# A change to a kernel

A Trainium2 kernel in Tile. Each change is traced through the code before it is run; then its result is given, and at the end why.

## The inputs

From the reference program:

~~~python
D_MODEL = 1024
BATCH = 1
SEQ = 2048
DEPTH = 1
DN_HEADS = 8
DN_HEAD_DIM = 128
DN_WIDTH = DN_HEADS * DN_HEAD_DIM
DN_CONV = 3
DN_CHUNK = 64
HY_WIDTH = 1024
HY_CONV = 3
HY_POS_DIM = 33
HY_FILTER_HIDDEN = 64
HY_MIN_DECAY = 3.07
HY_MAX_DECAY = 15.35
NORM_EPS = 1e-6
IN_SIZES = (3 * DN_WIDTH, DN_WIDTH, 2 * DN_HEADS, 2 * DN_HEADS,
            3 * HY_WIDTH, HY_WIDTH, 2 * D_MODEL)
IN_WIDTH = 4 * DN_WIDTH + 4 * DN_HEADS + 4 * HY_WIDTH + 2 * D_MODEL
kernel_name = "hybrid_gdn_hyena_parallel_encoder"
_drawn_inputs = setup_inputs
def setup_inputs(seed: int = 0) -> dict:
    key = jax.random.key(seed)
    ks = jax.random.split(key, 24)
    f32 = jnp.float32
    nrm = lambda k, shape, scale: jax.random.normal(k, shape, f32) * scale
    Dp = DEPTH
    x = jax.random.normal(ks[0], (BATCH, SEQ, D_MODEL), f32)
    norm_in_w = 1.0 + nrm(ks[1], (Dp, D_MODEL), 0.02)
    w_in = nrm(ks[2], (Dp, D_MODEL, IN_WIDTH), D_MODEL ** -0.5)
    dn_conv_w = nrm(ks[3], (Dp, DN_CONV, 3 * DN_WIDTH), DN_CONV ** -0.5)
    dn_a_log = jnp.log(jax.random.uniform(ks[4], (Dp, 2, DN_HEADS), f32, 1.0, 16.0))
    dt = jnp.exp(jax.random.uniform(ks[5], (Dp, 2, DN_HEADS), f32, math.log(1e-3), math.log(1e-1)))
    dn_dt_bias = dt + jnp.log(-jnp.expm1(-dt))
    dn_norm_w = 1.0 + nrm(ks[6], (Dp, DN_HEAD_DIM), 0.02)
    hy_conv_w = nrm(ks[7], (Dp, HY_CONV, 3 * HY_WIDTH), HY_CONV ** -0.5)
    hy_w1 = nrm(ks[8], (Dp, HY_POS_DIM, HY_FILTER_HIDDEN), HY_POS_DIM ** -0.5)
    hy_b1 = nrm(ks[9], (Dp, HY_FILTER_HIDDEN), 0.02)
    hy_w2 = nrm(ks[10], (Dp, HY_FILTER_HIDDEN, HY_FILTER_HIDDEN), HY_FILTER_HIDDEN ** -0.5)
    hy_b2 = nrm(ks[11], (Dp, HY_FILTER_HIDDEN), 0.02)
    hy_w3 = nrm(ks[12], (Dp, HY_FILTER_HIDDEN, 2 * HY_WIDTH), 0.1 * HY_FILTER_HIDDEN ** -0.5)
    hy_freq = 1.0 + nrm(ks[13], (Dp, HY_FILTER_HIDDEN), 0.02)
    base_decay = jnp.log(jnp.linspace(HY_MIN_DECAY, HY_MAX_DECAY, HY_WIDTH, dtype=f32))
    hy_log_decay = jnp.tile(base_decay, 2)[None, :] + nrm(ks[14], (Dp, 2 * HY_WIDTH), 0.05)
    hy_bias = nrm(ks[15], (Dp, HY_WIDTH), 0.1)
    w_dn_out = nrm(ks[16], (Dp, DN_WIDTH, D_MODEL), DN_WIDTH ** -0.5)
    w_hy_out = nrm(ks[17], (Dp, HY_WIDTH, D_MODEL), HY_WIDTH ** -0.5)
    w_out = nrm(ks[18], (Dp, D_MODEL, D_MODEL), D_MODEL ** -0.5)
    norm_out_w = 1.0 + nrm(ks[19], (D_MODEL,), 0.02)
    return {"x": x, "norm_in_w": norm_in_w, "w_in": w_in, "dn_conv_w": dn_conv_w,
            "dn_a_log": dn_a_log, "dn_dt_bias": dn_dt_bias, "dn_norm_w": dn_norm_w,
            "hy_conv_w": hy_conv_w, "hy_w1": hy_w1, "hy_b1": hy_b1, "hy_w2": hy_w2,
            "hy_b2": hy_b2, "hy_w3": hy_w3, "hy_freq": hy_freq, "hy_log_decay": hy_log_decay,
            "hy_bias": hy_bias, "w_dn_out": w_dn_out, "w_hy_out": w_hy_out, "w_out": w_out,
            "norm_out_w": norm_out_w}
def setup_inputs(seed=0):
    import zlib
    import numpy as np
    out = dict(_drawn_inputs(seed))
    spreads = {}
    factors = {'norm_in_w': 3.9,
     'dn_norm_w': 64.0,
     'hy_b1': 7.012,
     'hy_b2': 6.454,
     'hy_freq': 8.0,
     'norm_out_w': 8.045,
     'dn_a_log': 3.807,
     'dn_dt_bias': 2.7}
    for name, (base, spread) in spreads.items():
        noise = np.random.default_rng([zlib.crc32(name.encode()), seed]).standard_normal(out[name].shape)
        drawn = base * np.exp(spread * noise) if base else spread * noise
        out[name] = __import__('jax').numpy.asarray(drawn.astype(out[name].dtype))
    for name, factor in factors.items():
        out[name] = (out[name] * factor).astype(out[name].dtype)
    return out
~~~

## The kernel

This version passes the check below. Parts that the changes do not touch are left out, as marked.

~~~python
import math
from contextlib import ExitStack
from functools import partial
import numpy as np
import concourse.bacc as _bacc
import concourse.bass as bass
import concourse.tile as _tile
from concourse import mybir
from concourse.bass_utils import run_bass_kernel_spmd as _run
F32 = mybir.dt.float32
F32R = mybir.dt.float32r
AF = mybir.ActivationFunctionType
ALU = mybir.AluOpType
AX = mybir.AxisListType
PSUM = bass.MemoryType.PSUM
DRAM = bass.MemoryType.DRAM
L = 2048
D = 1024
H = 8
# ... lines 20 to 27 stand in the diff
    h = ((u + 0x7FF + ((u >> 12) & 1)) & np.uint32(0xFFFFF000)).view(np.float32)
    return [h, v - h]
def _fft_consts():
# ... lines 31 to 44 left out
    mi = np.zeros((32, 2, 64, 64, 2))
# ... lines 46 to 102 left out
    w3 = g(hy_w3)[0]
# ... lines 104 to 125 left out
def many(g, n):
    for i, _ in enumerate(g):
        if i % n == n - 1:
            yield
def pace(g, n, m):
    k = 0
    for i, _ in enumerate(g):
# ... lines 133 to 135 left out
class Ring:
    def __init__(self, pool, n, shape, dt, name):
        self.t = [pool.tile(shape, dt, name=f"{name}{i}") for i in range(n)]
        self.i = 0
    def next(self):
        t = self.t[self.i % len(self.t)]
        self.i += 1
        return t
class K:
    def __init__(self, nc, tc, A, out):
        self.nc, self.tc, self.A, self.out = nc, tc, A, out
        self.filler = iter(())
        self.later = []
    def load(self, out, in_):
        self.nc.sync.dma_start(out=out, in_=in_)
    def store(self, out, in_):
        self.nc.sync.dma_start(out=out, in_=in_)
    def split(self, h, l, src, eng_h=None, eng_l=None):
        nc = self.nc
        if eng_h == "act":
            nc.scalar.activation(h, src, AF.Copy)
        else:
            (eng_h or nc.vector).tensor_copy(h, src)
        (eng_l or nc.gpsimd).tensor_tensor(l, src, h.bitcast(F32), op=ALU.subtract)
    def mm3(self, ps, ah, al, bh, bl, first=True, last=True):
        nc = self.nc
        nc.tensor.matmul(ps, lhsT=ah, rhs=bh, start=first, stop=False)
        nc.tensor.matmul(ps, lhsT=ah, rhs=bl, start=False, stop=False)
        nc.tensor.matmul(ps, lhsT=al, rhs=bh, start=False, stop=last)
    def consts(self, pool, dram):
        nc, A = self.nc, self.A
        t = pool.tile([128, 6, 128], F32, name="masks")
        self.load(t, A["masks"])
        self.ms = [t[:, 0], t[:, 2]]
# ... lines 170 to 175 stand in the diff
        nc = self.nc
        P, N = y.shape
        k = pool.tile([P, N], F32, name="rk", tag=f"rk{P}")
# ... lines 179 to 188 left out
    def filt_hidden(self, pp, hd_dram):
        nc, tc, A = self.nc, self.tc, self.A
        N = 256
        with tc.tile_pool(name="fh", bufs=1, side="right") as cp:
# ... lines 193 to 206 left out
            for ck in range(L * 2 // N + 1):
# ... lines 208 to 216 left out
                if prev is not None:
                    p2 = pp.tile([128, N], F32, name="p2", tag="fb")
                    nc.tensor.matmul(p2, lhsT=w2, rhs=prev, start=True, stop=True)
                    y2 = cp.tile([128, N], F32, name="y2")
# ... lines 221 to 224 left out
                    for d in range(2):
                        ps_, cs = slice(64 * d, 64 * d + 64), slice(32 * d, 32 * d + 32)
# ... lines 227 to 232 left out
    def filt_taps(self, pp, hd_dram, rk_dram):
        nc, tc, A = self.nc, self.tc, self.A
        N = 256
        with tc.tile_pool(name="ft", bufs=1, side="right") as cp:
# ... lines 237 to 242 left out
            self.split(fkh, fkl, fk)
            prev = None
            for i in range(4 * 32 + 1):
                if i < 4 * 32:
# ... lines 247 to 253 stand in the diff
                        self.split(w3h, w3l, w3)
                        ld = cp.tile([128, N], F32, name="ld")
                        for r in range(4):
                            self.load(ld[32 * r:32 * r + 32], A["ld"][r % 2:r % 2 + 1, cs].broadcast_to([32, N]))
                        nc.scalar.activation(ld, ld, AF.Exp)
                    hd = cp.tile([128, 128], F32, name="hd", bufs=2)
                    self.load(hd, hd_dram[:, 128 * p:128 * p + 128])
                    hh = cp.tile([128, 128], F32R, name="hh", bufs=2)
                    hl = cp.tile([128, 128], F32R, name="hl", bufs=2)
# ... lines 263 to 274 stand in the diff
                    fl = cp.tile([128, N], F32R, name="fl", bufs=2)
                    self.split(fh, fl, f)
                if prev is not None:
# ... lines 278 to 284 stand in the diff
                    prev = (p, cs, fh, fl)
                yield
    def filt_freq(self, pp, rk_dram, kf_dram):
# ... lines 288 to 301 stand in the diff
                    h = cp.tile([128, N], F32R, name="h")
                    l = cp.tile([128, N], F32R, name="l")
# ... lines 304 to 310 stand in the diff
                    self.store(kf_dram[qs, :, qcs], ev)
                if i < 4 * 32:
                    prev = (s, cs, m, h, l)
                yield
    def conv_freq(self, pp, ru_dram, kf_dram, r2_dram):
        nc, tc, A = self.nc, self.tc, self.A
        sl = lambda t: t.rearrange("a (b s) c -> (a b) s c", s=32)
        ru, r2 = sl(ru_dram), sl(r2_dram)
        lo, hi = slice(0, 64), slice(64, 128)
        with tc.tile_pool(name="cf", bufs=2) as cp:
            prev = None
            for i in range(65):
                if i < 64:
                    s, c = i // 2, i % 2
                    cs = slice(512 * c, 512 * c + 512)
                    T = lambda n, dt=F32, b=1: cp.tile([128, 512], dt, name=n, bufs=b)
# ... lines 327 to 329 left out
                    raw = T("raw", b=2)
# ... lines 331 to 336 left out
                    else:
                        nc.gpsimd.memset(kk[:, 1], 0.0)
                        self.load(kk[lo, 0], kf_dram[s, lo, cs])
                        self.load(kk[64:65, 0], kf_dram[s, 64:65, cs])
                        self.load(kk[65:128, 0], kf_dram[s, 1:64, cs])
                        self.load(kk[1:64, 1], kf_dram[s, 65:128, cs])
                        self.load(kk[65:128, 1], kf_dram[s, 65:128, cs])
                    h, l = T("h", F32R, 3), T("l", F32R, 3)
# ... lines 345 to 351 stand in the diff
                    nc.gpsimd.tensor_tensor(y2, y2, kk[:, 1], op=ALU.mult)
                    nc.gpsimd.tensor_tensor(y, y, y2, op=ALU.add)
                    yh, yl = T("h", F32R, 3), T("l", F32R, 3)
                    self.split(yh, yl, y, eng_h="act", eng_l=nc.vector)
                if prev is not None:
# ... lines 357 to 363 stand in the diff
                    prev = (s, cs, m, yh, yl)
                yield
    def conv_back(self, pp, r2_dram, xz_dram, yg_dram):
        nc, tc, A = self.nc, self.tc, self.A
        with tc.tile_pool(name="cb", bufs=1) as cp:
            fi = cp.tile([128, 64], F32, name="fi")
            self.load(fi, A["fi"])
            for cb in range(8):
                xz = cp.tile([128, L], F32, name="xz")
                self.load(xz, xz_dram[cb])
# ... lines 374 to 380 stand in the diff
                        nc.tensor.matmul(ps[:, j], lhsT=r[:, j], rhs=fi, start=True, stop=True)
                    nc.vector.tensor_tensor(v(y), ps.rearrange("p a (u n) -> p (a u) n", n=32), v(xz), op=ALU.mult)
                    if g == 3:
                        self.store(yg_dram[cb], y)
                    yield
    def prep_h(self, xp, pp, nw, q):
        nc, A = self.nc, self.A
        ts_ = slice(256 * q, 256 * q + 256)
        S = [128, 4, 256]
# ... lines 390 to 399 left out
        ps = pp.tile([128, 256], F32, name="ss")
# ... lines 401 to 403 left out
        nc.scalar.activation(rb, ps, AF.Sqrt, scale=1.0 / D, bias=self.eps)
        nc.vector.reciprocal(rb, rb)
        for i in range(2):
            ks = slice(4 * i, 4 * i + 4)
# ... lines 408 to 411 left out
    def start(self, sz_dram):
        tc, A = self.tc, self.A
        with tc.tile_pool(name="x", bufs=1, side="right") as xp, tc.tile_pool(name="xw", bufs=4, side="right") as wp, \
                tc.tile_pool(name="xpp", bufs=2, space=PSUM) as pp, tc.tile_pool(name="xpj", bufs=3, space=PSUM) as pj:
# ... lines 416 to 418 left out
            for q in range(4):
# ... lines 420 to 423 left out
                if q < 2:
                    w.append(self.load_w(wp, A["wb"][24 + 2 * q + 1]))
                if q:
                    for h in range(4):
                        self.z_out(xp, h, q - 1, self.proj(pj, w[h], q - 1), sz_dram)
            for h in range(4):
# ... lines 430 to 447 stand in the diff
        ts_ = slice(512 * q, 512 * q + 512)
        for k in range(8):
            self.mm3(ps, w[0][:, k], w[1][:, k], self.hh[:, k, ts_], self.hl[:, k, ts_], k == 0, k == 7)
            if k in (2, 5, 7):
                next(self.filler, None)
# ... lines 453 to 459 left out
        nc.scalar.activation(out, ps, AF.Copy, scale=cw[:, 1:2])
# ... lines 461 to 472 left out
    def quarters(self, wp, pp, pool, src, cw, tag, done, w=None):
# ... lines 474 to 485 left out
    def hyena_in(self, wp, pp, tp, ru_dram, xz_dram):
        nc, tc, A = self.nc, self.tc, self.A
        cw = self.chy
        with tc.tile_pool(name="hy", bufs=1) as hp:
# ... lines 490 to 518 left out
                    pt = tp.tile([128, 4, 128], F32, name="pt")
# ... lines 520 to 524 left out
                    pt = tp.tile([128, 4, 128], F32, name="pt")
                    for j in range(4):
                        nc.tensor.matmul(pt[:, j], lhsT=fau[:, j % 2], rhs=ut[g // 2][:, 2 * (g % 2) + j // 2], start=True, stop=True)
                    ev = hp.tile([128, 4, 128], F32, name="ev", bufs=2)
# ... lines 529 to 557 left out
    def gates_in(self, pp, tp):
        nc, tc, A = self.nc, self.tc, self.A
        with tc.tile_pool(name="ba", bufs=2, side="right") as dp:
            raw = dp.tile([128, 8, 32], F32, name="baw", bufs=1)
# ... lines 562 to 567 left out
            for q in range(4):
                ps = pp.tile([64, 512], F32, name="pjb", tag="pj")
                for k in range(8):
                    for i, h in enumerate((self.hh, self.hl)):
# ... lines 572 to 574 left out
                bt = dp.tile([64, 512], F32, name="bt")
                nc.scalar.activation(bt, ps, AF.Copy)
# ... lines 577 to 588 stand in the diff
        with tc.tile_pool(name="di", bufs=2) as dp:
            def sums(h, j, sq, q):
                ps = tp.tile([128, 4], F32, name="pss", tag="pt")
                for c in range(4):
                    nc.tensor.matmul(ps[:, c:c + 1], lhsT=sq[:, 128 * c:128 * c + 128], rhs=self.ones[:, 0:1], start=True, stop=True)
# ... lines 594 to 596 left out
            def turn(h, r, q):
# ... lines 598 to 600 left out
                v = dp.tile([128, 4, 128], F32, name="sq")
                nc.vector.tensor_tensor(v, ps, self.kn[:, h, 4 * q:4 * q + 4].rearrange("p (a b) -> p a b", b=1).broadcast_to([128, 4, 128]), op=ALU.mult)
                put(h, 1, q, v)
                if q == 3:
                    ready(h)
# ... lines 606 to 615 stand in the diff
                put(h, (2, 0)[j], q, r.rearrange("p (c t) -> p c t", c=4))
                sq = dp.tile([128, 512], F32, name="sq")
                nc.gpsimd.tensor_tensor(sq, r, r, op=ALU.mult)
                self.later.append(partial(sums, h, j, sq, q))
            for h in range(H):
# ... lines 621 to 628 left out
    def gates_out(self, wp, pp, gt_dram):
        nc, tc, A = self.nc, self.tc, self.A
        with tc.tile_pool(name="go", bufs=2) as dp:
            for b in range(16):
                w = self.load_w(wp, A["wb"][64 + b])
                for q in range(4):
                    ps = self.proj(pp, w, q)
                    th = dp.tile([128, 512], F32, name="th")
                    nc.scalar.activation(th, ps, AF.Tanh, scale=0.5)
                    self.store(gt_dram[b, :, 512 * q:512 * q + 512], th)
    def gates_small(self, dp, pba):
        nc, A = self.nc, self.A
        V = nc.vector
        S = [128, NCH, 16]
# ... lines 643 to 647 left out
        nc.scalar.activation(e, e, AF.Exp, scale=-1.0)
# ... lines 649 to 652 left out
        V.tensor_tensor(self.beta, m, r, op=ALU.mult)
# ... lines 654 to 661 left out
        nc.scalar.activation(e, e, AF.Exp, scale=-1.0)
# ... lines 663 to 676 left out
        nc, A = self.nc, self.A
# ... lines 678 to 686 left out
    def delta_scalars(self, pool):
        S = [128, NCH, 16]
        self.mhalf = pool.tile([128, NCH], F32, name="mhalf")
# ... lines 690 to 696 stand in the diff
    def key_scalars(self, pool, h, j):
        nc = self.nc
        s = self.ss[:, j, h]
        nc.vector.tensor_scalar(s, s, EPS, None, op0=ALU.add)
# ... lines 701 to 703 left out
        rk = pool.tile([128, NCH], F32, name="rk")
        nc.vector.reciprocal(rk, s)
# ... lines 706 to 712 stand in the diff
        for g in range(4):
            cs = slice(4 * g, 4 * g + 4)
            col = lambda t, d: t[:, cs, 8 * d + h:8 * d + h + 1].broadcast_to(S4)
            kq, pk = [], []
            for n, i in (("ka", 0), ("qa", 2)):
                t = P.tile(S4, F32, name=n)
                self.load(t, kvq[h][cs, :, i].rearrange("c p t -> p c t"))
                kq.append(t)
            yield
            for r, n in enumerate("ab"):
                t = pp.tile(S4, F32, name="pk" + n, tag="f" + n)
                for j in range(4):
# ... lines 725 to 731 stand in the diff
                nc.tensor.matmul(pd, lhsT=self.ms[d], rhs=gm, start=True, stop=True)
                e = gm
                nc.scalar.activation(e, pd, AF.Exp)
                o = P.tile(S4, F32, name="co")
                nc.gpsimd.tensor_tensor(o, e, col(self.an, d), op=ALU.mult)
# ... lines 737 to 758 stand in the diff
            n = 31 - j
            t = P.tile([128, 240], F32, name="tm")
            tv = t[:, :n * j].rearrange("p (a b) -> p a b", b=j)
            nc.vector.tensor_tensor(tv, x[:, j + 1:, j:j + 1].broadcast_to([128, n, j]),
                                    x[:, j:j + 1, :j].broadcast_to([128, n, j]), op=ALU.mult)
            nc.vector.tensor_tensor(x[:, j + 1:, :j], x[:, j + 1:, :j], tv, op=ALU.add)
            if j % 3 == 0:
                yield
        nc.gpsimd.affine_select(x, x, pattern=[[1, 32], [-1, 32]], compare_op=ALU.is_gt, fill=0.0,
                                base=0, channel_multiplier=0)
# ... lines 769 to 847 stand in the diff
            for d in range(2):
                h, c = at(n, d)
                a = P.tile([128, 3, 128], F32, name=f"kvq{d}", bufs=3)
                self.load(a, kvq[h][c])
                b = P.tile([128, 2, 128], F32, name=f"ep{d}", bufs=3)
# ... lines 853 to 862 left out
        def finish(h, g, o, msq):
            cs = slice(4 * g, 4 * g + 4)
# ... lines 865 to 871 left out
            ps = pp.tile([128, 4, 128], F32, name="tr", tag="tr")
# ... lines 873 to 952 left out
        for _ in fin:
            pass
    def evac(self, o, i):
        self.ne = getattr(self, "ne", 0) + 1
        if self.ne % 2:
            self.nc.scalar.activation(o, i, AF.Copy)
        else:
# ... lines 960 to 970 stand in the diff
        N = ts_.stop - ts_.start
        r = []
        for cb in range(8):
            f = rp.tile([128, N], F32, name="rf", bufs=2)
            self.load(f, src[cb, :, ts_])
# ... lines 976 to 980 left out
    def dn_out(self, w, pp, og_dram, gt_dram, mh_dram):
        nc, tc = self.nc, self.tc
        with tc.tile_pool(name="ro", bufs=2) as rp:
            yield
            for q in range(4):
                ts_ = slice(512 * q, 512 * q + 512)
                r = self.rows(rp, og_dram, ts_, 10)
                for b in range(8):
                    gt = rp.tile([128, 512], F32, name="gt")
# ... lines 990 to 997 stand in the diff
            for _ in self.filler:
                pass
    def hy_out(self, wy, wo, pp, yg_dram, gt_dram, mh_dram):
        nc, tc, A = self.nc, self.tc, self.A
        N = 256
        with tc.tile_pool(name="rh", bufs=2) as rp:
            nw = rp.tile([128, D], F32, name="now", bufs=1)
            self.load(nw, A["nout"].broadcast_to([128, D]))
            def last(t, mh, ml):
                ts_ = slice(128 * t, 128 * t + 128)
                os_ = slice(128 * (t % 2), 128 * (t % 2) + 128)
                x = rp.tile([128, D], F32, name="x")
                self.load(x, A["x"][ts_])
                sq = rp.tile([128, 2], F32, name="sq")
                for c in range(2):
# ... lines 1013 to 1020 stand in the diff
                r = rp.tile([128, 1], F32, name="r")
                nc.vector.tensor_tensor(r, sq[:, 0:1], sq[:, 1:2], op=ALU.add)
                nc.scalar.activation(r, r, AF.Sqrt, scale=1.0 / D, bias=self.eps)
# ... lines 1024 to 1027 left out
            for e in range(L // N + 1):
                if e < L // N:
                    ts_ = slice(N * e, N * e + N)
                    r = self.rows(rp, yg_dram, ts_, 10)
                    mh = rp.tile([128, 8, N], F32R, name="mh")
                    ml = rp.tile([128, 8, N], F32R, name="ml")
                    for b in range(8):
                        gt = rp.tile([128, N], F32, name="gt")
                        self.load(gt, gt_dram[b, :, ts_])
                        ex = rp.tile([128, N], F32, name="ex")
# ... lines 1038 to 1044 stand in the diff
                if prev:
                    for t in range(2):
                        last(2 * (e - 1) + t, *prev)
                prev = (mh, ml)
    def run(self):
        nc, tc, A = self.nc, self.tc, self.A
        with tc.tile_pool(name="dr", bufs=1, space=DRAM) as dr, tc.tile_pool(name="c", bufs=1) as cp:
            T = lambda n, *s: dr.tile(list(s), F32, name=n)
            ru, rk, r2 = T("ru", 32, 128, D), T("rk", 32, 128, D), T("r2", 32, 128, D)
# ... lines 1054 to 1063 stand in the diff
            with ExitStack() as right:
                with tc.tile_pool(name="hT", bufs=1) as hp:
                    self.hh = hp.tile([128, 8, L], F32R, name="hh")
                    self.hl = hp.tile([128, 8, L], F32R, name="hl")
# ... lines 1068 to 1074 stand in the diff
                                    yield from self.filt_freq(fp, rk, kf)
                                self.filler = pace(filter1(), 3, 4)
                                self.hyena_in(wp, pp, tp, ru, xz)
                                for _ in self.filler:
                                    pass
                            self.delta_scalars(right.enter_context(tc.tile_pool(name="sc", bufs=1, side="right", **rt)))
# ... lines 1081 to 1087 stand in the diff
                        P = right.enter_context(tc.tile_pool(name="ch", bufs=1, side="right", **rt))
                        cps = right.enter_context(tc.tile_pool(name="chp", bufs=1, space=PSUM, **rt))
                        self.filler = many(self.chain(P, cps, kvq, ep, sz, og), 2)
                        self.gates_out(wp, pp, gt)
                        for _ in self.filler:
# ... lines 1093 to 1099 stand in the diff
                        yield from self.conv_back(fp, r2, xz, yg)
                    g = self.dn_out(w, pp, og, gt[0:8], mh)
                    next(g)
                    self.filler = conv()
# ... lines 1104 to 1110 stand in the diff
def kernel(**inputs):
    arrays = {**_arrange(**inputs), **_consts()}
    nc = _bacc.Bacc("TRN2", target_bir_lowering=False, num_devices=1)
    A = {n: nc.dram_tensor(f"in_{n}", list(a.shape), mybir.dt.from_np(a.dtype), kind="ExternalInput").ap()
# ... lines 1115 to 1120 left out
~~~

## The check

Each version is built for the chip and then run in the instruction-level simulator with its race detector on. The run must end, and the outputs must be finite and agree with the reference within bounds. A version can fail by a data race, a semaphore race, a deadlock, NaN or inf, wrong values, a read of memory that it has not written, or a refusal by the build. The simulator fills memory that was never written with NaN and refuses most reads of bytes that still belong to an earlier tile. Tile gives a tile its slot at its first write; tiles of one tag take their slots in the order in which the code first writes them, while other ready work may be reordered; a deadlock over slots is found when the kernel is built.

## Change 1, to the kernel above

~~~diff
--- before.py
+++ after.py
@@ -20,8 +20,8 @@
 NCH = 16
 EPS = 1e-6
 TWO_PI = 2.0 * math.pi
-CBLK = [[(slice(0, 64), slice(32, 128)), (slice(64, 96), slice(96, 128))],
-        [(slice(64, 128), slice(0, 96)), (slice(32, 64), slice(0, 32))]]
+PAIRS = [((0, 1), (2, 3)), ((1, 0), (3, 2))]
+HALF = (slice(0, 64), slice(64, 128))
 def _split(v):
     v = np.asarray(v, np.float32)
     u = v.view(np.uint32)
@@ -170,6 +170,8 @@
         self.mi = [t[:, 1], t[:, 3]]
         self.ones = t[:, 4]
         self.ident = t[:, 5]
+        self.fold = pool.tile([128, 64], F32, name="fold")
+        nc.vector.tensor_tensor(self.fold, self.ident[:, :64], self.ident[:, 64:], op=ALU.add)
         self.eps = pool.tile([128, 1], F32, name="eps")
         nc.vector.memset(self.eps, EPS)
     def sin(self, pool, y):
@@ -247,7 +249,7 @@
                     c, p = i // 32, i % 32
                     cs = slice(N * c, N * c + N)
                     if p == 0:
-                        w3 = cp.tile([128, N], F32, name="w3", tag="f")
+                        w3 = cp.tile([128, N], F32, name="w3", tag="f", bufs=2)
                         self.load(w3, A["w3"][:, cs])
                         w3h = cp.tile([128, N], F32R, name="w3h")
                         w3l = cp.tile([128, N], F32R, name="w3l")
@@ -263,12 +265,12 @@
                     self.split(hh, hl, hd)
                     pf = pp.tile([128, N], F32, name="pf", tag="fa")
                     self.mm3(pf, hh, hl, w3h, w3l)
-                    wn = cp.tile([128, N], F32, name="wn")
+                    wn = cp.tile([128, N], F32, name="wn", bufs=2)
                     nc.scalar.activation(wn, ld, AF.Exp, scale=tn[:, p:p + 1])
-                    f = cp.tile([128, N], F32, name="f")
+                    f = cp.tile([128, N], F32, name="f", bufs=2)
                     nc.vector.tensor_tensor(f, pf, wn, op=ALU.mult)
                     if p == 0:
-                        hb = cp.tile([1, N], F32, name="hb", tag="wn")
+                        hb = cp.tile([1, N], F32, name="hb", tag="wn", bufs=2)
                         self.load(hb, A["hb"][:, cs])
                         nc.vector.tensor_tensor(f[0:1], f[0:1], hb, op=ALU.add)
                     fh = cp.tile([128, N], F32R, name="fh", bufs=2)
@@ -278,7 +280,7 @@
                     qp, qcs, qh, ql = prev
                     pk = pp.tile([128, N], F32, name="pk", tag="fb")
                     self.mm3(pk, fkh, fkl, qh, ql)
-                    ev = cp.tile([128, N], F32, name="ev")
+                    ev = cp.tile([128, N], F32, name="ev", bufs=2)
                     nc.scalar.activation(ev, pk, AF.Copy)
                     self.store(rk_dram[qp, :, qcs], ev)
                 if i < 4 * 32:
@@ -288,14 +290,14 @@
         nc, tc, A = self.nc, self.tc, self.A
         rk = rk_dram.rearrange("a (b s) c -> (a b) s c", s=32)
         N = 256
-        with tc.tile_pool(name="kf", bufs=2, side="right") as cp:
+        with tc.tile_pool(name="kf", bufs=4, side="right") as cp:
             prev = None
             for i in range(4 * 32 + 1):
                 if i < 4 * 32:
                     s, c = i // 4, i % 4
                     cs = slice(N * c, N * c + N)
                     if c == 0:
-                        m = cp.tile([128, 2, 128], F32R, name="m")
+                        m = cp.tile([128, 2, 128], F32R, name="m", bufs=2)
                         nc.gpsimd.dma_start(out=m, in_=A["mbi"][s, :, 0:2])
                     raw = cp.tile([128, N], F32, name="raw")
                     self.load(raw, rk[:, s, cs])
@@ -304,7 +306,7 @@
                     self.split(h, l, raw)
                 if prev is not None:
                     qs, qcs, qm, qh, ql = prev
-                    pk = pp.tile([128, N], F32, name="pk", tag="fb")
+                    pk = pp.tile([128, N], F32, name="pk", tag="fa" if i % 2 else "fb")
                     self.mm3(pk, qm[:, 0], qm[:, 1], qh, ql)
                     ev = cp.tile([128, N], F32, name="ev")
                     nc.scalar.activation(ev, pk, AF.Copy)
@@ -345,7 +347,7 @@
                     self.split(h, l, raw, eng_l=nc.vector)
                     px = pp.tile([128, 512], F32, name="px", tag="fa")
                     self.mm3(px, m[:, 0], m[:, 1], h, l)
-                    y, y2 = T("y"), T("y2")
+                    y, y2 = T("y", b=2), T("y2", b=2)
                     nc.scalar.activation(y2[lo], px[hi], AF.Copy, scale=-1.0)
                     nc.scalar.activation(y2[hi], px[lo], AF.Copy)
                     nc.vector.tensor_tensor(y, px, kk[:, 0], op=ALU.mult)
@@ -357,7 +359,7 @@
                     qs, qcs, qm, qh, ql = prev
                     pi = pp.tile([128, 512], F32, name="pi", tag="fb")
                     self.mm3(pi, qm[:, 2], qm[:, 3], qh, ql)
-                    ev = cp.tile([128, 512], F32, name="ev", bufs=1)
+                    ev = cp.tile([128, 512], F32, name="ev")
                     nc.scalar.activation(ev, pi, AF.Copy)
                     self.store(r2[:, qs, qcs], ev)
                 if i < 64:
@@ -374,7 +376,7 @@
                 y = cp.tile([128, L], F32, name="y")
                 v = lambda t: t.rearrange("p (n b) -> p b n", b=64)[:, 16 * g:16 * g + 16]
                 for g in range(4):
-                    r = cp.tile([128, 8, 128], F32, name="r", bufs=2)
+                    r = cp.tile([128, 8, 128], F32, name="r", bufs=4)
                     self.load(r, r2_dram[8 * g:8 * g + 8, :, 128 * cb:128 * cb + 128].rearrange("a p c -> p a c"))
                     ps = pp.tile([128, 8, 64], F32, name="py", tag="fa")
                     for j in range(8):
@@ -430,18 +432,19 @@
                 self.z_out(xp, h, 3, self.proj(pj, w[h], 3), sz_dram)
     def z_out(self, pool, h, q, ps, sz_dram):
         nc = self.nc
-        th = pool.tile([128, 512], F32, name="th", bufs=1)
-        nc.scalar.activation(th, ps, AF.Tanh, scale=0.5)
-        r = pool.tile([128, 512], F32, name="r", bufs=2)
-        nc.vector.scalar_tensor_tensor(r, th, 1.0, ps, op0=ALU.add, op1=ALU.mult)
+        r = pool.tile([128, 512], F32, name="th", bufs=2)
+        nc.scalar.activation(r, ps, AF.Tanh, scale=0.5)
+        nc.vector.scalar_tensor_tensor(r, r, 1.0, ps, op0=ALU.add, op1=ALU.mult)
         nc.vector.tensor_scalar(r, r, self.dnw, None, op0=ALU.mult)
         self.store(sz_dram[h, :, 512 * q:512 * q + 512], r)
     def load_w(self, wp, src):
-        raw = wp.tile([128, 8, 128], F32, name="wraw", bufs=1)
-        self.load(raw, src)
         wh = wp.tile([128, 8, 128], F32R, name="wh")
         wl = wp.tile([128, 8, 128], F32R, name="wl")
-        self.split(wh, wl, raw)
+        for i in range(2):
+            ks = slice(4 * i, 4 * i + 4)
+            raw = wp.tile([128, 4, 128], F32, name="wraw", bufs=1)
+            self.load(raw, src[:, ks])
+            self.split(wh[:, ks], wl[:, ks], raw)
         return wh, wl
     def proj(self, pp, w, q):
         ps = pp.tile([128, 512], F32, name="pj")
@@ -577,12 +580,6 @@
                 for j in range(4):
                     nc.tensor.matmul(pba[:, 4 * q + j], lhsT=bt[:, 128 * j:128 * j + 128], rhs=i2, start=True, stop=True)
             self.gates_small(dp, pba)
-            for d in range(2):
-                ds_ = slice(8 * d, 8 * d + 8)
-                for m, o in ((self.mi[d], self.eg), (self.ms[d], self.es), (self.ones, self.gt)):
-                    ps = tp.tile([128, NCH, 8], F32, name="cs", tag="pt")
-                    nc.tensor.matmul(ps, lhsT=m, rhs=self.g[:, :, ds_], start=True, stop=True)
-                    nc.scalar.activation(o[:, :, ds_], ps, AF.Exp)
     def delta_in(self, wp, pp, tp, kvq, sz_dram, ready):
         nc, tc, A = self.nc, self.tc, self.A
         cw = self.cdn
@@ -606,10 +603,9 @@
             def put(h, w, q, t):
                 self.store(kvq[h][4 * q:4 * q + 4, :, w].rearrange("c p t -> p c t"), t)
             def done(h, j, q, o):
-                th = dp.tile([128, 512], F32, name="th", bufs=1)
-                nc.scalar.activation(th, o, AF.Tanh)
-                r = dp.tile([128, 512], F32, name="r")
-                nc.vector.scalar_tensor_tensor(r, th, 1.0, o, op0=ALU.add, op1=ALU.mult)
+                r = dp.tile([128, 512], F32, name="th")
+                nc.scalar.activation(r, o, AF.Tanh)
+                nc.vector.scalar_tensor_tensor(r, r, 1.0, o, op0=ALU.add, op1=ALU.mult)
                 if j == 2:
                     self.later.append(partial(turn, h, r, q))
                     return
@@ -690,7 +686,7 @@
         self.nc.vector.memset(self.mhalf, -0.5)
         self.phalf = pool.tile([128, NCH], F32, name="phalf")
         self.nc.vector.memset(self.phalf, 0.5)
-        for n in ("beta", "g", "eg", "gt", "an", "es"):
+        for n in ("beta", "g", "an"):
             setattr(self, n, pool.tile(S, F32, name=n))
         self.ss = pool.tile([128, 2, H, NCH], F32, name="ss")
         self.kn = pool.tile([128, H, NCH], F32, name="kn")
@@ -706,7 +702,7 @@
         for d in range(2):
             an = self.an[:, :, 8 * d + h]
             nc.vector.scalar_tensor_tensor(an, self.beta[:, :, 8 * d + h], -1.0, rk, op0=ALU.mult, op1=ALU.mult)
-    def corr(self, P, pp, h, kvq, dg, cdr, ep):
+    def corr(self, P, pp, h, kvq, dg, c32, c64, ep):
         nc = self.nc
         S4 = [128, 4, 128]
         blk = lambda b: slice(32 * b, 32 * b + 32)
@@ -725,7 +721,7 @@
                     nc.tensor.matmul(t[:, j], lhsT=kq[0][:, j], rhs=kq[r][:, j], start=True, stop=True)
                 pk.append(t)
             for d in range(2):
-                gm = P.tile(S4, F32, name="gm")
+                gm = P.tile(S4, F32, name="gm", bufs=2)
                 nc.gpsimd.tensor_tensor(gm, self.mi[d].rearrange("p (a b) -> p a b", a=1).broadcast_to(S4), col(self.g, d), op=ALU.mult)
                 yield
                 pd = pp.tile(S4, F32, name="pd", tag="fc")
@@ -737,22 +733,25 @@
                 nc.vector.tensor_tensor(o, pk[0], o, op=ALU.mult)
                 od = P.tile([128, 4, 32], F32, name="od")
                 for b in range(4):
-                    nc.gpsimd.tensor_copy(od[blk(b)], o[blk(b), :, blk(b)])
+                    nc.scalar.activation(od[blk(b)], o[blk(b), :, blk(b)], AF.Copy)
                 self.store(dg[d, cs].rearrange("c b j i -> (b j) c i"), od)
-                for rs, ks in CBLK[d]:
-                    self.store(cdr[d, rs, cs, ks], o[rs, :, ks])
+                for u, v in PAIRS[d]:
+                    self.store(c32[blk(u), cs, blk(v)], o[blk(u), :, blk(v)])
+                self.store(c64[HALF[d], cs, HALF[1 - d]], o[HALF[d], :, HALF[1 - d]])
                 sg = 1 - 2 * d
                 nc.gpsimd.affine_select(e, e, pattern=[[0, 4], [sg, 128]], compare_op=ALU.is_ge, fill=0.0,
                                         base=0, channel_multiplier=-sg)
                 nc.vector.tensor_tensor(e, pk[1], e, op=ALU.mult)
                 self.store(ep[d, cs, :, 1].rearrange("c p i -> p c i"), e)
                 yield
-    def invert32(self, P, dg, iv):
+    def invert32(self, P, dg, nf, tf):
         nc = self.nc
         lt = P.tile([128, 32, 32], F32, name="lt")
         x = P.tile([128, 32, 32], F32, name="xi")
-        for d, t in ((0, lt), (1, x)):
-            self.load(t[64 * d:64 * d + 64], dg[d].rearrange("c b j i -> (c b) j i"))
+        lanes = lambda t, p: t.rearrange("c (a p) r s -> p (c a) (r s)", p=2)[p]
+        for v in range(4):
+            d, p = v // 2, v % 2
+            self.load((lt, x)[d][32 * v:32 * v + 32].rearrange("p a b -> p (a b)"), lanes(dg[d], p))
         nc.vector.tensor_copy(x[0:64], lt[0:64].rearrange("p a b -> p b a"))
         yield
         for j in range(1, 31):
@@ -769,79 +768,106 @@
         nc.gpsimd.memset(x.rearrange("p a b -> p (a b)")[:, 0:1024:33], 1.0)
         xt = P.tile([128, 32, 32], F32, name="xt", tag="lt")
         nc.vector.tensor_copy(xt, x.rearrange("p a b -> p b a"))
-        for w, t in ((0, x), (1, xt)):
-            self.store(iv[w].rearrange("d c b r s -> (d c b) (r s)"), t.rearrange("p a b -> p (a b)"))
+        for v in range(4):
+            d, p = v // 2, v % 2
+            f = lambda t: t[32 * v:32 * v + 32].rearrange("p a b -> p (a b)")
+            self.store(lanes(nf[p ^ d], p), f((xt, x)[d]))
+            if p == d:
+                self.store(lanes(tf, p), f((x, xt)[d]))
         yield
-    def invert(self, P, pp, E, D64, iv, cdr, ep):
+    def invert(self, P, pp, Z, nf, tf, c32, c64, ep):
         nc = self.nc
         blk = lambda b: slice(32 * b, 32 * b + 32)
-        lo, hi = slice(0, 64), slice(64, 128)
-        for n in range(8):
-            d, g = n % 2, n // 2
+        pairs = PAIRS[0] + PAIRS[1]
+        lo, hi = HALF
+        G, ptw, p2w = Z
+        for g in range(4):
             cs = slice(4 * g, 4 * g + 4)
-            Ed, Dd = E[d], D64.next()
-            s64, t64 = (lo, hi) if d == 0 else (hi, lo)
-            prs = ((0, 1), (2, 3)) if d == 0 else ((1, 0), (3, 2))
-            Cd = P.tile([128, 4, 128], F32, name="C", bufs=2)
-            for rs, ks in CBLK[d]:
-                self.load(Cd[rs, :, ks], cdr[d, rs, cs, ks])
-            Ec, Dc = [P.tile([128, 4, 32], F32, name=n_) for n_ in ("Ec", "Dc")]
-            for t, w in ((Ec, 1 - d), (Dc, d)):
-                self.load(t, iv[w, d, cs].rearrange("c b r s -> (b r) c s"))
-            yield
-            for b in range(4):
-                nc.gpsimd.tensor_copy(Ed[blk(b), :, blk(b)], Ec[blk(b)])
-            for b in ((0, 1), (2, 3))[d]:
-                nc.gpsimd.tensor_copy(Dd[blk(b), :, 32 * (b % 2):32 * (b % 2) + 32], Dc[blk(b)])
-            pt = P.tile([128, 4, 32], F32, name="pt")
-            for s, t in prs:
-                ps = pp.tile([128, 4, 32], F32, name="l32", tag="lv")
-                for c in range(4):
-                    nc.tensor.matmul(ps[blk(t), c], lhsT=Cd[blk(s), c, blk(t)], rhs=Dc[blk(s), c], start=True, stop=True)
-                self.evac(pt[blk(t)], ps[blk(t)])
-            yield
-            for i, (s, t) in enumerate(prs):
-                ps = pp.tile([128, 4, 32], F32, name="l32", tag="lv")
-                for c in range(4):
-                    nc.tensor.matmul(ps[blk(s), c], lhsT=pt[blk(t), c], rhs=Ec[blk(t), c], start=True, stop=True)
-                self.evac(Ed[blk(s), :, blk(t)], ps[blk(s)])
-                if i == d:
-                    ps = pp.tile([128, 4, 32], F32, name="l32", tag="lv")
-                    for c in range(4):
-                        nc.tensor.matmul(ps[blk(t), c], lhsT=Ec[blk(t), c], rhs=pt[blk(t), c], start=True, stop=True)
-                    self.evac(Dd[blk(t), :, 32 * d:32 * d + 32], ps[blk(t)])
-            yield
-            p2 = P.tile([128, 4, 64], F32, name="p2")
+            Ca, Cb = [P.tile([128, 4, 128], F32, name=n) for n in ("Ca", "Cb")]
+            Dm, Em, Sm = [P.tile([128, 4, 32], F32, name=n) for n in ("Dm", "Em", "Sm")]
+            self.load(Ca, c32[:, cs])
+            self.load(Cb, c64[:, cs])
+            for t, f in ((Dm, tf), (Em, nf[1]), (Sm, nf[0])):
+                self.load(t, f[cs].rearrange("c b r s -> (b r) c s"))
+            yield
+            ps = pp.tile([128, 4, 32], F32, name="l32", tag="lv")
+            for c in range(4):
+                nc.tensor.matmul(ps[:, c], lhsT=Ca[:, c], rhs=Dm[:, c], start=True, stop=True)
+            for s, t in pairs:
+                self.evac(ptw[blk(t), :, blk(s)], ps[blk(t)])
+            T = P.tile([128, 4, 64], F32, name="T")
+            for b, m in enumerate((Sm, Em, Em, Sm)):
+                self.evac(G[blk(b), :, blk(b)], m[blk(b)])
+            for b, m in enumerate((Em, Sm, Sm, Em)):
+                self.evac(T[blk(b), :, blk(b % 2)], m[blk(b)])
+            yield
+            ps = pp.tile([128, 4, 32], F32, name="l32", tag="lv")
+            for c in range(4):
+                nc.tensor.matmul(ps[:, c], lhsT=ptw[:, c], rhs=Em[:, c], start=True, stop=True)
+            for b, t, v in ((0, G, 1), (3, G, 2), (1, T, 0), (2, T, 1)):
+                self.evac(t[blk(b), :, blk(v)], ps[blk(b)])
+            yield
             ps = pp.tile([128, 4, 64], F32, name="l64", tag="lv")
             for c in range(4):
-                nc.tensor.matmul(ps[t64, c], lhsT=Cd[s64, c, t64], rhs=Dd[s64, c], start=True, stop=True)
-            self.evac(p2[t64], ps[t64])
+                nc.tensor.matmul(ps[:, c], lhsT=G[:, c], rhs=self.fold, start=True, stop=True)
+            D64 = P.tile([128, 4, 64], F32, name="D64")
+            self.evac(D64, ps)
             yield
             ps = pp.tile([128, 4, 64], F32, name="l64", tag="lv")
             for c in range(4):
-                nc.tensor.matmul(ps[s64, c], lhsT=p2[t64, c], rhs=Ed[t64, c, t64], start=True, stop=True)
-            self.evac(Ed[s64, :, t64], ps[s64])
-            self.store(ep[d, cs, :, 0].rearrange("c p i -> p c i"), Ed)
-            yield
-    def delta_prep(self, pp, kvq, dg, cdr, ep, iv, ready):
+                nc.tensor.matmul(ps[:, c], lhsT=Cb[:, c], rhs=D64[:, c], start=True, stop=True)
+            self.evac(p2w[hi, :, lo], ps[hi])
+            self.evac(p2w[lo, :, hi], ps[lo])
+            yield
+            ps = pp.tile([128, 4, 64], F32, name="l64", tag="lv")
+            for c in range(4):
+                nc.tensor.matmul(ps[:, c], lhsT=p2w[:, c], rhs=T[:, c], start=True, stop=True)
+            X = P.tile([128, 4, 64], F32, name="X")
+            self.evac(X, ps)
+            for d in range(2):
+                a, b = HALF[d], HALF[1 - d]
+                o = ep[d, cs, :, 0].rearrange("c p i -> p c i")
+                self.store(o[a, :, a], G[a, :, a])
+                self.store(o[a, :, b], X[a])
+                self.store(o[b, :, b], T[b])
+            yield
+    def delta_prep(self, pp, kvq, dg, c32, c64, ep, nf, tf, ready):
+        nc = self.nc
         with self.tc.tile_pool(name="co", bufs=1, side="right") as P:
-            E = [P.tile([128, 4, 128], F32, name=f"E{d}") for d in range(2)]
-            D64 = Ring(P, 2, [128, 4, 64], F32, "D")
-            for t in E + D64.t:
-                self.nc.gpsimd.memset(t, 0.0)
+            Z = [P.tile([128, 4, 128], F32, name=n) for n in ("G", "ptw", "p2w")]
+            for t in Z:
+                nc.gpsimd.memset(t, 0.0)
+            for t in c32 + c64:
+                for g in range(4):
+                    self.store(t[:, 4 * g:4 * g + 4], Z[0])
+            for h in range(H):
+                for d in range(2):
+                    b, a = HALF[1 - d], HALF[d]
+                    for g in range(4):
+                        self.store(ep[h][d, 4 * g:4 * g + 4, b, 0, a].rearrange("c p i -> p c i"), Z[0][b, :, a])
             none = iter(())
+            n = len(c32)
             for h in range(H + 2):
                 while h < H and h not in ready:
                     yield
-                gs = [self.corr(P, pp, h, kvq, dg[h % 2], cdr[h], ep[h]) if h < H else none,
-                      self.invert32(P, dg[(h - 1) % 2], iv[h - 1]) if 1 <= h <= H else none,
-                      self.invert(P, pp, E, D64, iv[h - 2], cdr[h - 2], ep[h - 2]) if h >= 2 else none]
+                i, j, k = h, h - 1, h - 2
+                gs = [self.corr(P, pp, i, kvq, dg[i % 2], c32[i % n], c64[i % n], ep[i]) if i < H else none,
+                      self.invert32(P, dg[j % 2], nf[j % 2], tf[j % 2]) if 0 <= j < H else none,
+                      self.invert(P, pp, Z, nf[k % 2], tf[k % 2], c32[k % n], c64[k % n], ep[k]) if k >= 0 else none]
                 while gs:
                     gs = [g for g in gs if next(g, 1) is None]
                     yield
     def chain(self, P, pp, kvq, ep, sz_dram, og_dram):
         nc = self.nc
         N = H * NCH
+        for n in ("eg", "gt", "es"):
+            setattr(self, n, P.tile([128, NCH, 16], F32, name=n))
+        for d in range(2):
+            ds_ = slice(8 * d, 8 * d + 8)
+            for m, o in ((self.mi[d], self.eg), (self.ms[d], self.es), (self.ones, self.gt)):
+                ps = pp.tile([128, NCH, 8], F32, name="cs", tag="tr")
+                nc.tensor.matmul(ps, lhsT=m, rhs=self.g[:, :, ds_], start=True, stop=True)
+                nc.scalar.activation(o[:, :, ds_], ps, AF.Exp)
         ops, kts = {}, {}
         at = lambda n, d: (n // NCH, n % NCH if d == 0 else NCH - 1 - n % NCH)
         def fetch(n):
@@ -960,11 +986,13 @@
             self.nc.vector.tensor_copy(o, i)
     def out_w(self, wp, src):
         nc = self.nc
-        raw = wp.tile([128, 8, 128], F32, name="oraw", bufs=1)
-        self.load(raw.rearrange("p a b -> p (a b)") if len(src.shape) == 2 else raw, src)
-        h = wp.tile([128, 8, 128], F32R, name="owh")
-        l = wp.tile([128, 8, 128], F32R, name="owl")
-        self.split(h, l, raw, eng_l=nc.vector)
+        h = wp.tile([128, D], F32R, name="owh")
+        l = wp.tile([128, D], F32R, name="owl")
+        for i in range(2):
+            ks = slice(512 * i, 512 * i + 512)
+            raw = wp.tile([128, 512], F32, name="oraw", bufs=1)
+            self.load(raw, src[:, ks])
+            self.split(h[:, ks], l[:, ks], raw, eng_l=nc.vector)
         return h, l
     def rows(self, rp, src, ts_, n):
         nc = self.nc
@@ -990,8 +1018,9 @@
                     self.load(gt, gt_dram[b, :, ts_])
                     ps = pp.tile([128, 512], F32, name="pj")
                     for k in range(8):
-                        self.mm3(ps, w[b][0][:, k], w[b][1][:, k], r[k][0], r[k][1], k == 0, k == 7)
-                        if k in (3, 7):
+                        ks = slice(128 * k, 128 * k + 128)
+                        self.mm3(ps, w[b][0][:, ks], w[b][1][:, ks], r[k][0], r[k][1], k == 0, k == 7)
+                        if k in (2, 5, 7):
                             next(self.filler, None)
                     nc.vector.scalar_tensor_tensor(gt, gt, 1.0, ps, op0=ALU.add, op1=ALU.mult)
                     self.store(mh_dram[b, :, ts_], gt)
@@ -1013,8 +1042,7 @@
                     cs = slice(512 * c, 512 * c + 512)
                     ps = pp.tile([128, 512], F32, name="pf")
                     for k in range(8):
-                        v = [i.rearrange("p a b -> p (a b)")[:, cs] for i in wo[k]]
-                        self.mm3(ps, mh[:, k, os_], ml[:, k, os_], v[0], v[1], k == 0, k == 7)
+                        self.mm3(ps, mh[:, k, os_], ml[:, k, os_], wo[k][0][:, cs], wo[k][1][:, cs], k == 0, k == 7)
                     nc.vector.scalar_tensor_tensor(x[:, cs], ps, 0.5, x[:, cs], op0=ALU.mult, op1=ALU.add)
                     jk = rp.tile([128, 512], F32, name="jk", bufs=1)
                     nc.scalar.activation(jk, x[:, cs], AF.Square, accum_out=sq[:, c:c + 1])
@@ -1038,7 +1066,8 @@
                         self.load(ex, mh_dram[b, :, ts_])
                         ps = pp.tile([128, N], F32, name="pj")
                         for k in range(8):
-                            self.mm3(ps, wy[b][0][:, k], wy[b][1][:, k], r[k][0], r[k][1], k == 0, k == 7)
+                            ks = slice(128 * k, 128 * k + 128)
+                        self.mm3(ps, wy[b][0][:, ks], wy[b][1][:, ks], r[k][0], r[k][1], k == 0, k == 7)
                         nc.vector.scalar_tensor_tensor(gt, gt, 1.0, ps, op0=ALU.add, op1=ALU.mult)
                         nc.gpsimd.tensor_tensor(gt, gt, ex, op=ALU.add)
                         self.split(mh[:, b], ml[:, b], gt, eng_h="act", eng_l=nc.vector)
@@ -1054,10 +1083,10 @@
             xz, yg, og, sz = T("xz", 8, 128, L), T("yg", 8, 128, L), T("og", 8, 128, L), T("sz", 8, 128, L)
             mh, hd, gt, kf = T("mh", 8, 128, L), T("hd", 128, 4096), T("gt", 16, 128, L), T("kf", 32, 128, D)
             dg = [T(f"dg{i}", 2, NCH, 4, 32, 32) for i in range(2)]
+            nf, tf = [T(f"nf{i}", 2, NCH, 4, 32, 32) for i in range(2)], [T(f"tf{i}", NCH, 4, 32, 32) for i in range(2)]
+            c32, c64 = [[T(f"c{n}_{i}", 128, NCH, 128) for i in range(3)] for n in (32, 64)]
             kvq = [T(f"kvq{h}", NCH, 128, 3, 128) for h in range(H)]
             ep = [T(f"ep{h}", 2, NCH, 128, 2, 128) for h in range(H)]
-            ivd = [T(f"ivd{h}", 2, 2, NCH, 4, 32, 32) for h in range(H)]
-            cdr = [T(f"cdr{h}", 2, 128, NCH, 128) for h in range(H)]
             self.consts(cp, None)
             self.small_inputs(cp)
             rt = dict(reuse_waits="tile")
@@ -1068,7 +1097,7 @@
                     self.start(sz)
                     with tc.tile_pool(name="w", bufs=2, **rt) as wp, tc.tile_pool(name="pj", bufs=3, space=PSUM, **rt) as pp:
                         with tc.tile_pool(name="tp", bufs=1, space=PSUM, **rt) as tp:
-                            with tc.tile_pool(name="fp1", bufs=1, space=PSUM, **rt) as fp:
+                            with tc.tile_pool(name="fp1", bufs=2, space=PSUM, **rt) as fp:
                                 def filter1():
                                     yield from self.filt_hidden(fp, hd)
                                     yield from self.filt_taps(fp, hd, rk)
@@ -1081,7 +1110,7 @@
                             self.gates_in(pp, tp)
                             with tc.tile_pool(name="fp2", bufs=1, space=PSUM, **rt) as fp:
                                 ready = set()
-                                self.filler = many(self.delta_prep(fp, kvq, dg, cdr, ep, ivd, ready), 2)
+                                self.filler = many(self.delta_prep(fp, kvq, dg, c32, c64, ep, nf, tf, ready), 2)
                                 self.delta_in(wp, pp, tp, kvq, sz, ready.add)
                                 for _ in self.filler:
                                     pass
@@ -1093,7 +1122,7 @@
                             pass
                         right.close()
             with tc.tile_pool(name="ow", bufs=14, **rt) as wp:
-                w = [self.out_w(wp, A["wdn"][b]) for b in range(8)]
+                w = [self.out_w(wp, A["wdn"][b].rearrange("p a b -> p (a b)")) for b in range(8)]
                 with tc.tile_pool(name="opj", bufs=3, space=PSUM, **rt) as pp, tc.tile_pool(name="ofp", bufs=2, space=PSUM, **rt) as fp:
                     def conv():
                         yield from self.conv_freq(fp, ru, kf, r2)
@@ -1104,7 +1133,7 @@
                     for _ in g:
                         pass
             with tc.tile_pool(name="ow2", bufs=16, **rt) as wp:
-                wy = [self.out_w(wp, A["why"][b]) for b in range(8)]
+                wy = [self.out_w(wp, A["why"][b].rearrange("p a b -> p (a b)")) for b in range(8)]
                 wo = [self.out_w(wp, A["wo"][:, k]) for k in range(8)]
                 with tc.tile_pool(name="opj2", bufs=4, space=PSUM, **rt) as pp:
                     self.hy_out(wy, wo, pp, yg, gt[8:16], mh)
~~~

### Trace

1. Diff in order, what each hunk touches.
 - Constants: `CBLK` gives way to `PAIRS`, `HALF`. `consts`: new `fold` [128,64].
 - `filt_taps`: `bufs=2` on `w3`/`f`, `wn`/`hb`, `ev`. `filt_freq`: pool `bufs=4`, `m` kept at 2, `pk` alternates tags `fa`/`fb`.
 - `conv_freq`, `conv_back`: `y`, `y2`, `ev`, `r` deeper.
 - `z_out`, `done`: tanh computed in place in tag `th`, 2 slots. `load_w`: halves through one `wraw`.
 - `gates_in`: `eg`/`es`/`gt` sums move to `chain`. `delta_scalars` drops those tiles.
 - `corr`: `od` copies on ScalarE, stores to `c32`, `c64`. `invert32`: lane layout, `nf`, `tf`.
 - `invert`: both directions merged through `G`, `ptw`, `p2w`, `T`, `X`. `delta_prep`: zeroing and rotation.
 - `out_w`, `dn_out`, `hy_out`: flat weight tiles, new slices. `run`: new DRAM tiles, `fp1` `bufs=2`.

2. `fold`: `ident[:, :64]` plus `ident[:, 64:]` gives 1 at column p mod 64. Both inputs start at partition 0 of one loaded tile, and VectorE writes all 128x64 before any use. Closed.

3. In-place tanh: `nc.scalar.activation(r, ps, AF.Tanh, scale=0.5)` writes `r`, then VectorE reads `r` and `ps` and writes `r` element for element. `ps` is the only PSUM tensor input, within the Trainium skill's limit of one per VectorE instruction. Tile orders the two engines through `r`.

4. `load_w`: per call, `raw` half 0 is loaded and split, then half 1 takes the single slot after the split's readers release it. `wh`, `wl` halves 0:4 and 4:8 cover all eight blocks. `out_w`: columns 0:512 and 512:1024 cover D; `wdn` and `why` are flattened at the call, while `wo` is passed as is and was previously accepted as a two-dimensional source. Slots: 8 held of 14, then 16 held of 16. No wait cycle shows.

5. PSUM: `fp1` with `bufs=2` and tags `fa`, `fb` is 4 banks, plus `pj` 3 and `tp` with `pt` 1 makes 8. This fits if no other tag exists there; `pjb` uses tag `pj`.

6. Moved sums: `eg`, `gt`, `es` are now allocated in `chain` and written by ScalarE from `cs` (tag `tr`, same 2 KiB bank class) before the loops. `self.g` is allocated in `delta_scalars` and remains. `an` remains. The left-out body of `gates_small` cannot be checked for the dropped names.

7. Do the lanes of `invert32` match their readers? Lane v = 2d+p holds blocks b = 2a+p. `nf[p ^ d]` receives xt for d=0 and x for d=1; `tf` receives x for d=0,p=0 and xt for d=1,p=1. Then `Sm` (`nf[0]`) has d=0 in blocks 0,2 and d=1 in blocks 1,3; `Em` has d=0 in blocks 1,3 and d=1 in 0,2. `Dm` block 0 is d=0's x, block 1 is d=1's xt. Every block of nf and tf gets a writer, so the loads find written DRAM.

8. `c32`, `c64`: `delta_prep` stores `Z[0]` (zeroed) over all 16 chunks in each of the three buffers. For h, `corr` writes i%3 while `invert` reads (h-2)%3; at h=3, writing buffer 0 meets head 0's reads finished at h=2. For `nf`, `invert32` writes (h-1)%2 and `invert` reads h%2, distinct. Closed.

9. First product of `invert`, g=0: `Ca` full, block (0,1) for d=0 and (1,0) for d=1. Out block t is Ca[s,t]^T Dm[s]; for (0,1) it goes to `ptw[blk(1), :, blk(0)]`. The four evacuations use pairs (0,1),(2,3),(1,0),(3,2); the rest of `ptw` stays zero from the memset.

10. Who fills `G`? Diagonal blocks from Sm,Em,Em,Sm, then (0,1) and (3,2) from the second product. The rest is zero because `G` is in `Z`, memset in `delta_prep`. `p2w` is likewise in `Z`. `Ca`, `Cb`, `Dm`, `Em`, `Sm`, `D64`, `X` are written whole.

11. Who fills `T`? It is `T = P.tile([128, 4, 64], F32, name="T")`, allocated inside the loop, not in `Z`. Writes: `T[blk(b), :, blk(b % 2)]` for b=0..3 gives blocks (0,0),(1,1),(2,0),(3,1). The second product adds `(1, T, 0), (2, T, 1)`, blocks (1,0) and (2,1). Six of eight blocks are covered. Is (0,1), partitions 0:32 columns 32:64, or (3,0), partitions 96:128 columns 0:32, written elsewhere? No memset of `T` appears; this whole hunk is printed, and `delta_prep` zeroes only `Z`.

12. Are these blocks read? `nc.tensor.matmul(ps[:, c], lhsT=p2w[:, c], rhs=T[:, c], ...)` reads all 128 partitions and 64 columns, and `self.store(o[b, :, b], T[b])` reads 64 partitions by all columns. The zero weights do not help: 0 times NaN is NaN. At g=0 of head 0, those bytes are either never written or left from an earlier tile in the right-side space. Later trips reuse the slot under a new tile with the same two blocks unwritten. This happens on every schedule.

13. `hy_out`: the loop body is only `ks = slice(...)`; `self.mm3` stands after it, so it runs once with k=7, `first` False, `last` True. Products k=0..6 are missing, and no matmul starts the group in that `pj` slot, so by the Trainium skill's PSUM page it adds onto stale data wherever the written bit is set. A certain fault, at the kernel's end. `dn_out` keeps its call inside the loop, with `ks` right, and pulls three fillers instead of two, drained afterwards.

14. Weighing: the unwritten blocks of `T` are met during the delta preparation, long before `hy_out`. The first matmul over `T` (or its store) reads bytes its tile never received. If the simulator only let NaN flow, the symptom would be NaN, but the cause is an unwritten read. The lost sum in `hy_out` would be a fault later in any case. The forecast is a refused read of unwritten or stale memory in `invert`.

Verdict before the run: it reads memory that it has not written, or goes out of bounds (chance of passing: 2 in 100).

### Result

The version read memory that it had not written, or went out of bounds.

~~~text
RuntimeError: Attempt to read data for sbuf tensor T_14314 (id: 2597) accessed memory that's potentially conflicting with
  - sb1_11768 (line 640, 
~~~

## Trying a fix

Steps 11 and 12 found it: `T_14314` (id 2597) is the loop's `T`, and `sb1_11768`, where the message is cut after line 640, is a conflicting tensor. A memset supplies both zero blocks. Step 13's misplaced `self.mm3` in `hy_out` also needs mending.

~~~diff
--- before.py
+++ after.py
@@ -797,4 +797,5 @@
                 self.evac(ptw[blk(t), :, blk(s)], ps[blk(t)])
             T = P.tile([128, 4, 64], F32, name="T")
+            nc.gpsimd.memset(T, 0.0)
             for b, m in enumerate((Sm, Em, Em, Sm)):
                 self.evac(G[blk(b), :, blk(b)], m[blk(b)])
@@ -1068,5 +1069,5 @@
                         for k in range(8):
                             ks = slice(128 * k, 128 * k + 128)
-                        self.mm3(ps, wy[b][0][:, ks], wy[b][1][:, ks], r[k][0], r[k][1], k == 0, k == 7)
+                            self.mm3(ps, wy[b][0][:, ks], wy[b][1][:, ks], r[k][0], r[k][1], k == 0, k == 7)
                         nc.vector.scalar_tensor_tensor(gt, gt, 1.0, ps, op0=ALU.add, op1=ALU.mult)
                         nc.gpsimd.tensor_tensor(gt, gt, ex, op=ALU.add)
~~~

The memset writes all of `T` before the six block copies, so the product and the store find zeros in blocks (0,1) and (3,0), which a triangular inverse needs. Tile orders it through `T`, and no space is added. The indented `mm3` restores eight products per group, the first with `start` set. The remaining risk is a fault that the early stop hid, such as a use of the dropped gate tiles in the left-out lines. Chance of passing: 88 in 100.

The patched version passed the check.

The run confirms that the two edits together pass; the patched version was not run on a chip. The memset cures the fault: the bytes the product and the stores read are now written. It adds one GpSimd write per `g`, which the copies into `T` must follow. Allocating `T` once in `delta_prep` and zeroing it there, as is done for the tiles of `Z`, should serve too, since no later write touches the two blocks. No run tested the `hy_out` hunk alone.

## Why change 1 failed

The deciding rule is the checker's: a matmul or a store may not read bytes that still belong to an earlier tile, whatever they would be multiplied by. The message as printed does not say whether the matmul or a store was refused; both read the unwritten blocks. Before the change, `E` and the `D64` ring were allocated once and zeroed in `delta_prep`, and `p2` was read only on `t64`, the half just written.

A chip would be harmed: the stores put `T[lo]` and `T[hi]` into `ep`, stale blocks included, and the matmul multiplies those blocks by the filled halves `p2w[lo, :, hi]` and `p2w[hi, :, lo]`, so even finite stale values would spoil `X`. Not run on a chip.

The trace in hindsight. The trace's forecast was right, and steps 11 and 12 decided it. The result settles that the checker refuses the read before any NaN or wrong value is reported.

One premise of step 12 does not hold: it speaks of zero weights over the missing blocks. Partitions 0:32 of `p2w` hold data in columns `hi` and partitions 96:128 in columns `lo`, so finite stale values would enter `X` as well as NaN; the forecast does not depend on this. Step 6 rested on left-out lines of `gates_small`, and step 5 on tags in left-out lines; the patched version passes with both untouched.

Step 13's second fault, `self.mm3` outside the `k` loop of `hy_out`, is real in the code but was not reached by the failing run. The patched version indents the call back into the loop.

To carry over. When separate per-block tiles are merged into one tile read across all partitions, list every block written against the full range read, and for each block left over find another write that covers it, such as a memset, or narrow the read.
